# A change to a kernel

A Trainium2 kernel in raw Bass for eight cores. Each change is traced through the code before it is run; then its result is given, and at the end why.

## The inputs

From the reference program:

~~~python
D_MODEL = 2048
BATCH = 1
SEQ = 512
DEPTH = 1
MIX_WIDTH = D_MODEL
GLA_HEADS = 4
GLA_DV = MIX_WIDTH // 2 // GLA_HEADS
GLA_DK = GLA_DV // 2
GLA_RANK = 16
GLA_TAU = 16.0
GLA_CHUNK = 64
ATT_HEADS = 16
ATT_HD = (MIX_WIDTH - GLA_HEADS * GLA_DV) // ATT_HEADS
DILATED_PATTERNS = ((128, 1), (512, 4), (2048, 16))
PEER_NKEYS = 128
PEER_EXPERTS = PEER_NKEYS * PEER_NKEYS
PEER_HEADS = 8
PEER_TOPK = 16
PEER_DQ = 256
PEER_TOKEN_BLOCK = 64
EPS = 1e-6
NEG = -1e30
GLA_QK = GLA_HEADS * GLA_DK
GLA_V = GLA_HEADS * GLA_DV
ATT_W = ATT_HEADS * ATT_HD
IN_SPLITS = (GLA_QK, GLA_QK, GLA_V, GLA_V, GLA_RANK, GLA_RANK, ATT_W, ATT_W, ATT_W)
IN_WIDTH = sum(IN_SPLITS)
kernel_name = "hymba_gla_dilated_peer_encoder"
_drawn_inputs = setup_inputs
def setup_inputs(seed: int = 0) -> dict:
    key = jax.random.key(seed)
    ks = jax.random.split(key, 20)
    nrm = lambda k, shape, scale: jax.random.normal(k, shape, jnp.float32) * scale
    L = DEPTH
    return {
        "x": nrm(ks[0], (BATCH, SEQ, D_MODEL), 1.0),
        "norm1_g": 1.0 + nrm(ks[1], (L, D_MODEL), 0.02),
        "w_in": nrm(ks[2], (L, D_MODEL, IN_WIDTH), D_MODEL ** -0.5),
        "gla_gate_up_f": nrm(ks[3], (L, GLA_RANK, GLA_QK), GLA_RANK ** -0.5),
        "gla_gate_bias_f": nrm(ks[4], (L, GLA_QK), 0.1),
        "gla_gate_up_b": nrm(ks[5], (L, GLA_RANK, GLA_QK), GLA_RANK ** -0.5),
        "gla_gate_bias_b": nrm(ks[6], (L, GLA_QK), 0.1),
        "gla_norm_g": 1.0 + nrm(ks[7], (L, GLA_DV), 0.02),
        "att_norm_g": 1.0 + nrm(ks[8], (L, ATT_W), 0.02),
        "w_out": nrm(ks[9], (L, MIX_WIDTH, D_MODEL), MIX_WIDTH ** -0.5),
        "norm2_g": 1.0 + nrm(ks[10], (L, D_MODEL), 0.02),
        "peer_w_q": nrm(ks[11], (L, D_MODEL, PEER_HEADS * PEER_DQ), D_MODEL ** -0.5),
        "peer_sub_keys": nrm(ks[12], (L, PEER_HEADS, 2, PEER_NKEYS, PEER_DQ // 2), (PEER_DQ // 2) ** -0.5),
        "peer_u": nrm(ks[13], (L, PEER_EXPERTS, D_MODEL), D_MODEL ** -0.5),
        "peer_v": nrm(ks[14], (L, PEER_EXPERTS, D_MODEL), 0.5),
        "final_norm_g": 1.0 + nrm(ks[15], (D_MODEL,), 0.02),
    }
def setup_inputs(seed=0):
    import zlib
    import numpy as np
    out = dict(_drawn_inputs(seed))
    spreads = {}
    factors = {}
    for name, (base, spread) in spreads.items():
        noise = np.random.default_rng([zlib.crc32(name.encode()), seed]).standard_normal(out[name].shape)
        drawn = base * np.exp(spread * noise) if base else spread * noise
        out[name] = __import__('jax').numpy.asarray(drawn.astype(out[name].dtype))
    for name, factor in factors.items():
        out[name] = (out[name] * factor).astype(out[name].dtype)
    return out
~~~

## The kernel

This version passes the check below. Parts that the changes do not touch are left out, as marked.

~~~python
from contextlib import ExitStack
import concourse.bass as bass
import numpy as np
from concourse import mybir
F32 = mybir.dt.float32
F32R = mybir.dt.float32r
U32 = mybir.dt.uint32
ALU = mybir.AluOpType
ACT = mybir.ActivationFunctionType
AX = mybir.AxisListType
CORES = 8
P = 128
# ... lines 13 to 16 left out
OWN = T // CORES
D = 2048
KD = D // P
HEADS, DK, DV, RANK = 4, 128, 256, 16
DVT = DV // P
ATT_HEADS, HD = 16, 64
PAIRS = ATT_HEADS // 2
NKEYS, PEER_HEADS, TOPK = 128, 8, 16
# ... lines 25 to 30 left out
QUARTER = 4
XT = KD // QUARTER
LAST = QUARTER - 1
# ... lines 34 to 45 left out
M_OG, M_OA, M_Q = places("og"), places("oa"), places("q")[0]
H_END = M_OA[-1]
SPLIT = sorted([M_GATE, *M_GK, *M_AK, *M_AB, *M_XT, *M_AV[0], *M_AV[1]])
LOADS = ([("w", 0)] + [(what, i) for i in range(1, XT) for what in ("w", "x")]
# ... lines 50 to 53 left out
HEAD_BLOCKS = PEER_HEADS // 2
K_ORDER = (0, 2, 1, 3)
TURN_Q = (M_Q + LAST,) + tuple(min(M_Q + 4 * b + 4, NTILES - 1) for b in range(1, HEAD_BLOCKS))
KEY_Q = (M_Q + LAST,) + tuple(min(M_Q + 4 * b + 5, NTILES - 1) for b in range(1, HEAD_BLOCKS))
# ... lines 58 to 64 stand in the diff
N2_BANKS = (6, 7, 0, 1)
GATHERS = [("u", r) for r in range(TOPK)]
for _r in range(ROUNDS - TOPK):
    GATHERS += [("v", _r), ("u", _r + TOPK)]
GATHERS += [("v", _r) for _r in range(ROUNDS - TOPK, ROUNDS)]
# ... lines 70 to 75 left out
C_BACK = C_COUNT + TOPK
# ... lines 77 to 86 left out
def bank_of(m):
    if m >= M_Q:
        return 2 + (m - M_Q) // 4 % 2
    for job, bank in zip(OWN_JOBS, OWN_BANKS):
        if m in job:
            return bank
    for job, bank in zip(M_GV, (5, 4)):
# ... lines 94 to 105 left out
FIRST_GATHER = len(LOADS)
RING = 9
# ... lines 108 to 111 left out
FIRST_ONCE = FIRST_PART + len(PARTS)
# ... lines 113 to 115 left out
FREE_AFTER = {RING: M_AB[2], RING + 1: M_AB[2], RING + 2: M_AB[3], RING + 3: M_AB[3], PART_0: M_AB[0], PART_4: M_AB[0],
# ... lines 117 to 124 left out
def all_places():
    free, found = [(-1, p) for p in range(RING)] + [(m, p) for p, m in FREE_AFTER.items()], []
# ... lines 127 to 134 left out
def place_of(n):
    return PLACES[n]
def load_before(n):
    return next((i for i in range(n - 1, -1, -1) if place_of(i) == place_of(n)), None)
def uses(n):
    first = FIRST_GATHER if n >= FIRST_GATHER else 1
    return sum(place_of(i) == place_of(n) for i in range(first, n + 1))
class Chain:
    def __init__(self, eng, sem):
        self.eng, self.sem, self.n = eng, sem, 0
    def __call__(self, ins):
        self.after(self.mark(ins))
    def mark(self, ins):
        self.n += 1
        ins.then_inc(self.sem, 1)
        return self.n
    def after(self, n):
        self.eng.wait_ge(self.sem, n)
def layer(nc, x_first, x_t, x_tok, x_own, weights, gate_w, peer_u, peer_v, sub_keys, table, gate_up, gate_mask, gate_add, scan_mask, dist, count,
          gain_f, out):
    with ExitStack() as ctx:
        def sb(name, shape, dt=F32):
            return ctx.enter_context(nc.sbuf_tensor(name, shape, dt))
        def sem(name):
            return ctx.enter_context(nc.semaphore(name))
        psum = ctx.enter_context(nc.psum_tensor("psum", [P, 8, T], F32))
# ... lines 161 to 202 left out
        at = work[0:OWN, 5888:6144].rearrange("p (b d q) -> p b d q", b=2, d=2)
# ... lines 204 to 221 left out
        keys = late[:, 4096:6144].rearrange("p (n k) -> p n k", k=NKEYS)
# ... lines 223 to 230 left out
        def tk(n, width=256):
            return after_own[:, 256 * n:256 * n + width] if n < 4 else after_values[:, 1024 + 256 * n:1024 + 256 * n + width]
        tk_in, tk_cut = [tk(n).rearrange("p (c k) -> p c k", c=2) for n in (0, 1)]
        pair_sum, pair_cut = tk(2), tk(3)
        picked = tk(4, 512).rearrange("p (c a b) -> p c a b", a=TOPK, b=TOPK)
        tiny = tk(6).rearrange("p (n k) -> p n k", k=TOPK)
        val, idx, idx_f = tiny[:, 0:2], tiny[:, 2:4].bitcast(U32), tiny[:, 4:6]
        top, place, place_2, place_f = tiny[:, 6], tiny[:, 8].bitcast(U32), tiny[:, 9:11].bitcast(U32), tiny[:, 11:13]
        sel, expert_f = tiny[:, 13:15], tiny[:, 15]
        q_t = tk(7)
        experts = tk(8)[:, 0:ROUNDS].bitcast(U32)
        gates, dots, weight, gelu = [tk(8)[:, 64 * n:64 * n + 64] for n in (1, 2, 3)] + [tk(9)[:, 0:64]]
# ... lines 243 to 249 stand in the diff
        s_gather = [sem(f"s_gather{n}") for n in range(FIRST_ONCE)]
        s_first_x, s_first_w = [[sem(f"{name}{i}") for i in range(2)] for name in ("s_first_x", "s_first_w")]
        s_first_hi, s_first_lo = sem("s_first_hi"), sem("s_first_lo")
        s_w_hi, s_w_lo, s_tile_done = sem("s_w_hi"), sem("s_w_lo"), sem("s_tile_done")
        s_table, s_gate_tables, s_att_tables, s_late_tables = [sem(n) for n in (
            "s_table", "s_gate_tables", "s_att_tables", "s_late_tables")]
        s_ones, s_act_hi, s_act_lo, s_own_x = sem("s_ones"), sem("s_act_hi"), sem("s_act_lo"), sem("s_own_x")
        s_x_square, s_x_added, s_r_sums, s_inverse, s_rms, s_r_twice = [sem(n) for n in (
            "s_x_square", "s_x_added", "s_r_sums", "s_inverse", "s_rms", "s_r_twice")]
        s_vector_step, s_scalar_step, s_pool_step = sem("s_vector_step"), sem("s_scalar_step"), sem("s_pool_step")
        s_rows_taken, s_turned, s_gq, s_gr, s_silu, s_aq_zero, s_aq = [sem(n) for n in (
            "s_rows_taken", "s_turned", "s_gq", "s_gr", "s_silu", "s_aq_zero", "s_aq")]
        s_gate_taken, s_ext, s_z, s_gate_log, s_la, s_cum, s_decay = [sem(n) for n in (
            "s_gate_taken", "s_ext", "s_z", "s_gate_log", "s_la", "s_cum", "s_decay")]
        s_v_rows, s_decayed, s_scores, s_at_copied, s_at_masked = [sem(n) for n in (
            "s_v_rows", "s_decayed", "s_scores", "s_at_copied", "s_at_masked")]
        s_weighed, s_mix, s_mix_hi, s_mix_lo, s_half_mixed, s_mixed = [sem(n) for n in (
            "s_weighed", "s_mix", "s_mix_hi", "s_mix_lo", "s_half_mixed", "s_mixed")]
        s_head_square, s_head_inverse, s_head_rms, s_gla_y = [sem(n) for n in (
            "s_head_square", "s_head_inverse", "s_head_rms", "s_gla_y")]
        s_ak_taken, s_logits, s_biased, s_max, s_probs, s_probs_turned, s_counted, s_prob_sum = [sem(n) for n in (
            "s_ak_taken", "s_logits", "s_biased", "s_max", "s_probs", "s_probs_turned", "s_counted", "s_prob_sum")]
        s_values, s_y_gained, s_y_att = sem("s_values"), sem("s_y_gained"), sem("s_y_att")
        s_att_square, s_att_sum, s_att_inverse, s_att_rms, s_att_out = [sem(n) for n in (
            "s_att_square", "s_att_sum", "s_att_inverse", "s_att_rms", "s_att_out")]
        s_residual, s_h_part, s_h_rows, s_h_turned, s_h_summed, s_h_gain, s_h_square, s_square_folded, s_n2_turned = [sem(n) for n in (
# ... lines 276 to 282 stand in the diff
        s_x2_square, s_x2_folded, s_f_inverse, s_f_rms, s_final, s_final_2, s_gained, s_gain_f, s_gain_spread, s_gain_rows, s_out = [sem(n) for n in (
            "s_x2_square", "s_x2_folded", "s_f_inverse", "s_f_rms", "s_final", "s_final_2", "s_gained", "s_gain_f", "s_gain_spread", "s_gain_rows", "s_out")]
        block = ctx.enter_context(nc.Block())
        def landed(eng, n):
# ... lines 287 to 294 stand in the diff
                part = (*PARTS, *ONCE_PARTS)[p - FIRST_PART]
                return late[:, D * part:D * (part + 1)]
            return ring[:, p] if p < RING else ring_more[:, FREED[p - RING]]
        def features(i):
            return x_first_t[:, KD:KD + D] if i == 0 else buffer(turn_of_features(i))
        def gains_of(k):
            return x_first_t[:, k:k + 1]
        def place_free(eng, n):
            last = load_before(n)
            if last is None:
                if n >= RING:
                    eng.wait_ge(s_tile_done, FREE_AFTER[place_of(n)] + 1)
            elif last < FIRST_GATHER:
                what, m = LOADS[last]
                if what == "x":
                    eng.wait_ge(s_act_lo, QUARTER * (m + 1))
                    eng.wait_ge(s_x_square, m + 1)
                elif m == 0:
                    eng.wait_ge(s_first_lo, QUARTER)
                elif m in SPLIT:
                    eng.wait_ge(s_w_lo, SPLIT.index(m))
                else:
                    eng.wait_ge(s_tile_done, m + 1)
            else:
                what, r = GATHERS[last - FIRST_GATHER]
                eng.wait_ge(s_dot if what == "u" else s_v_round, r + 1)
        @block.sync
        def _(sp):
            for i in range(2):
                c, w = slice(FIRST_HALF * i, FIRST_HALF + D // 2 * i), slice(D // 2 * i, D // 2 * (i + 1))
                sp.dma_start(x_first_t[:, c], x_first[:, c]).then_inc(s_first_x[i], 16)
                sp.dma_start(buffer(0)[:, w], weights[0, :, w]).then_inc(s_first_w[i], 16)
            for n in range(1, FIRST_GATHER):
                place_free(sp, n)
# ... lines 329 to 331 left out
                elif m in M_XT:
                    src = x_tok[M_XT.index(m)]
# ... lines 334 to 341 stand in the diff
            sp.dma_start(out[:, 0:BLOCK], x_out[:, 0:BLOCK]).then_inc(s_out, 16)
            sp.wait_ge(s_out, 32)
        @block.gpsimd
        def _(pool):
            link = Chain(pool, s_pool_step)
            pool.wait_ge(s_act_lo, QUARTER)
# ... lines 348 to 353 left out
            nc.gpsimd.tensor_tensor(own_x[:, :, :], act_hi[:, :, 0:OWN].bitcast(F32), act_lo[:, :, 0:OWN].bitcast(F32), ALU.add).then_inc(s_own_x, 1)
            for h in range(HEADS):
                pool.wait_ge(s_at_copied, 2 * (h + 1))
                for b in range(2):
                    for d in range(2):
                        nc.gpsimd.affine_select(out=at[:, b, d], in_=at[:, b, d], compare_op=ALU.is_ge, fill=0.0, base=-1 if b > d else 0,
# ... lines 360 to 365 left out
            for n, a in enumerate(POOL_SUMS):
# ... lines 367 to 370 left out
                if n:
                    pool.wait_ge(s_values, POOL_SUMS[n - 1] + 1)
# ... lines 373 to 392 stand in the diff
        @block.scalar
        def _(eng):
            link = Chain(eng, s_scalar_step)
            def split(m):
                n, w = turn_of(m), SPLIT.index(m)
# ... lines 398 to 400 left out
                nc.scalar.copy(w_hi[:, w % 2], buffer(n)).then_inc(s_w_hi, 1)
# ... lines 402 to 412 left out
            def value_rows(b):
                eng.wait_ge(s_rms, 1)
                eng.wait_ge(s_tile_done, M_AV[b][-1] + 1)
                for s in range(AT):
                    nc.scalar.activation(vbuf[:, HALF_VALUES * b + BLOCK * s:HALF_VALUES * b + BLOCK * (s + 1)], psum[:, s], ACT.Copy, scale=r_tok[:, s:s + 1]).then_inc(s_v_rows, 1)
            def gate_logs(h):
# ... lines 419 to 424 left out
                nc.scalar.activation(la, la, ACT.Ln, bias=1.0).then_inc(s_gate_log, 1)
            def gate_exps(h):
# ... lines 427 to 431 left out
                for d in range(2):
                    block = in_time(decay[:, n, T * d:T * d + P])
                    link.mark(nc.scalar.activation(grow[:, d], block, ACT.Exp, bias=mid[:, n, 0, d:d + 1], scale=-1.0 / TAU))
                    last = link.mark(nc.scalar.activation(q_local[:, d], in_time(decay[:, n, T * d:T * d + P])[:, 0], ACT.Exp, bias=mid[:, n, 1, d:d + 1], scale=1.0 / TAU))
                link.after(last)
                nc.scalar.activation(decay[:, n], decay[:, n], ACT.Exp, scale=1.0 / TAU).then_inc(s_decay, 1)
            def copy_at(h):
# ... lines 439 to 443 left out
                for b in range(2):
                    nc.scalar.activation(at[:, b], psum[0:OWN, HEAD_BANKS[h], HALF * b:HALF * b + P].rearrange("p (d q) -> p d q", q=OWN),
                                         ACT.Copy, scale=r_twice[0:OWN, 2 * b:2 * b + 1]).then_inc(s_at_copied, 1)
# ... lines 447 to 449 left out
            def head_squares(b):
                eng.wait_ge(s_tile_done, M_GV[b][-1] + 1)
                eng.wait_ge(s_turned, len(OWN_JOBS) + b)
                nc.scalar.activation(rows[:, 256:512], psum[:, bank_of(M_GV[b][0]), 0:DV], ACT.Square,
                                     accum_out=g_r[:, b:b + 1]).then_inc(s_head_square, 1)
            def head_rows(b):
                root(g_r[:, b:b + 1], s_head_inverse, b + 1, s_head_rms)
                eng.wait_ge(s_head_rms, b + 1)
                nc.scalar.activation(rows[:, 0:256], psum[:, bank_of(M_GV[b][0]), 0:DV], ACT.Copy, scale=g_r[:, b:b + 1]).then_inc(s_rows_taken, 1)
# ... lines 459 to 467 stand in the diff
                nc.scalar.activation(sq, features(i), ACT.Square).then_inc(s_x_square, 1)
            def features_hi(k):
                nc.scalar.activation(act_hi[:, k], features(k // QUARTER)[:, BLOCK * (k % QUARTER):BLOCK * (k % QUARTER + 1)],
                                     ACT.Copy, scale=gains_of(k)).then_inc(s_act_hi, 1)
            eng.wait_ge(s_ones, 1)
            nc.scalar.activation(a_r, ones[:, 0:1], ACT.Copy)
            for n in range(2):
# ... lines 475 to 478 left out
                for i in (2 * n, 2 * n + 1):
                    c = slice(BLOCK * i, BLOCK * (i + 1))
                    nc.scalar.copy(w_hi[:, 0, c], buffer(0)[:, c]).then_inc(s_first_hi, 1)
            eng.dma_start(const[:, :], table).then_inc(s_table, 16)
            for i in range(1, XT):
                split(i)
                landed(eng, turn_of_features(i))
                for k in range(QUARTER * i, QUARTER * (i + 1)):
# ... lines 487 to 541 left out
            for i in range(1, QUARTER):
# ... lines 543 to 546 left out
            for i in range(2):
# ... lines 548 to 550 left out
                nc.scalar.activation(junk, h_rows[:, BLOCK * i:BLOCK * (i + 1)], ACT.Square, accum_out=ss[:, i:i + 1]).then_inc(s_h_square, 1)
            eng.wait_ge(s_turned, len(OWN_JOBS) + 2)
            for e in range(2):
                c, to = slice(256 * e, 256 * (e + 1)), slice(P * e, P * (e + 1))
                eng.wait_ge(s_tile_done, M_Q + 2 * e + 2)
                nc.scalar.copy(rows[:, c], psum[:, FIRST_BANKS[e], c]).then_inc(s_q_rows, 1)
                eng.wait_ge(s_q_turned, e + 1)
# ... lines 558 to 581 stand in the diff
            for i in range(2):
                eng.wait_ge(s_gain_spread, i + 1)
                nc.scalar.copy(gain_f_t[:, BLOCK * i:BLOCK * (i + 1)], psum[:, 2 + i]).then_inc(s_gain_rows, 1)
            eng.wait_ge(s_n2_rms, 1)
            nc.scalar.activation(unused_root, r2, ACT.Sqrt)
            for i in range(2):
# ... lines 588 to 590 left out
                nc.scalar.activation(junk, psum[:, H_BANKS[i]], ACT.Square, accum_out=ss_f[:, i:i + 1]).then_inc(s_x2_square, 1)
# ... lines 592 to 594 left out
            nc.scalar.activation(x_out[:, BLOCK:2 * BLOCK], x_out[:, BLOCK:2 * BLOCK], ACT.Copy, scale=r_f).then_inc(s_final_2, 1)
# ... lines 596 to 598 left out
        def _(pe):
            def parts(m, columns):
                return [w[:, SPLIT.index(m) % 2].rearrange("p (k c) -> p k c", c=columns) for w in (w_hi, w_lo)]
# ... lines 602 to 662 left out
            def own_tile(m, first, last_part, features, bank, tokens):
                landed(pe, turn_of(m))
                tile_in = buffer(turn_of(m)).rearrange("p (k c) -> p k c", c=BLOCK)
                for i in range(QUARTER):
                    half = i % 2
# ... lines 668 to 694 left out
            def before(m):
# ... lines 696 to 730 left out
                elif m in M_OA:
                    if m == M_OA[0]:
                        pe.wait_ge(s_ak_taken, 2)
                    pe.wait_ge(s_y_gained, M_OA.index(m) + 1)
                elif m > M_Q + 4 and (m - M_Q) % 4 == 0:
                    pe.wait_ge(s_q_rows, (m - M_Q) // 4)
            def between(m, k):
                if m == M_GATE and k == 2:
                    sum_squares()
                elif m == M_GK[0] and k == 6:
                    z(0)
                elif m == M_GK[1] and k == 3:
# ... lines 743 to 812 left out
            def tile(m):
                if m in SPLIT[1:]:
                    pe.wait_ge(s_w_lo, SPLIT.index(m))
# ... lines 816 to 833 left out
                else:
# ... lines 835 to 840 left out
                    for job, bank in zip(OWN_JOBS, OWN_BANKS):
                        if m in job:
                            q = job.index(m)
                            own_tile(m, q == 0, q == LAST, q, bank, lambda k: own_x[:, k])
            def first_queries(m, t):
                landed(pe, turn_of(m))
                e, part = t // 2, t % 2
                tile_in = buffer(turn_of(m)).rearrange("p (k c) -> p k c", c=256)
                for n, k in enumerate(FIRST_FEATURES[part]):
# ... lines 850 to 853 left out
                    half = n % 2
                    last = nc.tensor.matmul(psum[OWN * half:OWN * (half + 1), FIRST_BANKS[e], 256 * e:256 * (e + 1)], h_gain[:, k], tile_in[:, n],
                                            start=(part == 0 and n < 2), stop=(part == 1 and n >= 6))
                last.then_inc(s_tile_done, 1)
            def turn_first(e):
                pe.wait_ge(s_q_rows, e + 1)
                for a in (2 * e, 2 * e + 1):
                    last = nc.tensor.matmul(psum[:, FOLD_BANKS[e], OWN * a:OWN * (a + 1)], rows[:, P * a:P * (a + 1)], fold[:, 0:OWN], start=True, stop=True)
                last.then_inc(s_q_turned, 1)
            def first_scores(e):
                pe.wait_ge(s_q_t, e + 1)
# ... lines 865 to 872 stand in the diff
                nc.tensor.matmul(psum[:, 5], ones[:, :], sq_sum, start=True, stop=True).then_inc(s_r_sums, 1)
            def turn(j):
# ... lines 875 to 881 left out
            def z(h):
# ... lines 883 to 885 left out
                c = slice(DK * h, DK * (h + 1))
# ... lines 887 to 914 left out
            def pair_c(a):
# ... lines 916 to 925 left out
                halves = [slice(HD * e, HD * (e + 1)) for e in range(2)]
# ... lines 927 to 929 left out
                if a in POOL_SUMS:
                    pe.wait_ge(s_prob_sum, POOL_SUMS.index(a) + 1)
# ... lines 932 to 962 left out
            for m in range(NTILES):
                tile(m)
                after(m)
                if m == M_Q + 2:
                    first_scores(0)
                elif m == M_Q + LAST:
# ... lines 969 to 972 left out
                for b in range(1, HEAD_BLOCKS):
                    if m == TURN_Q[b]:
                        pe.wait_ge(s_q_rows, b + 2)
                        pe.wait_ge(s_q_t, b + 1)
                        if b == 1:
                            pe.wait_ge(s_n2_inverse, 1)
                        folded(psum[:, 4]).then_inc(s_q_turned, 1)
                    if m == KEY_Q[b]:
                        pe.wait_ge(s_q_t, b + 2)
# ... lines 982 to 988 stand in the diff
                        last.then_inc(s_key_scores, 1)
                if m == KEY_Q[0] + 1:
# ... lines 991 to 1002 left out
            for g, (what, r) in enumerate(GATHERS):
                if what != "v":
                    continue
                b, k = divmod(r, TOPK)
# ... lines 1007 to 1009 left out
                v_rows = buffer(FIRST_GATHER + g)
# ... lines 1011 to 1020 left out
        def _(dve):
            link = Chain(dve, s_vector_step)
            def rest(m):
                w = SPLIT.index(m)
                dve.wait_ge(s_w_hi, w)
                if m == M_GATE:
                    raw, hi = [v.rearrange("p (k c) -> p k c", c=P) for v in (buffer(turn_of(m)), w_hi[:, w % 2])]
                    for c in (16, 48):
                        last = nc.vector.tensor_tensor(hi[:, :, c:c + 16], raw[:, :, c:c + 16], hi[:, :, c:c + 16].bitcast(F32), ALU.subtract)
                        link.mark(last) if c == 16 else last.then_inc(s_w_lo, 1)
                    return
                nc.vector.tensor_tensor(w_lo[:, w % 2], buffer(turn_of(m)), w_hi[:, w % 2].bitcast(F32), ALU.subtract).then_inc(s_w_lo, 1)
# ... lines 1033 to 1088 left out
            def mix_of(h):
                dve.wait_ge(s_at_masked, 4 * (h + 1))
                nc.vector.tensor_tensor(mix[0:OWN, 0:3:2], at[:, :, 0], at[:, :, 1], ALU.add).then_inc(s_mix, 1)
# ... lines 1092 to 1103 left out
            def add_squares(i):
# ... lines 1105 to 1109 left out
                else:
                    last = nc.vector.tensor_tensor(sq_sum, sq[:, 0:T], sq[:, T:2 * T], ALU.add)
                last.then_inc(s_x_added, 1)
                dve.wait_ge(s_x_added, i + 1)
            def features_lo(k):
                dve.wait_ge(s_act_hi, k + 1)
                nc.vector.scalar_tensor_tensor(
                    out=act_lo[:, k], in0=features(k // QUARTER)[:, BLOCK * (k % QUARTER):BLOCK * (k % QUARTER + 1)],
                    scalar=gains_of(k), in1=act_hi[:, k].bitcast(F32), op0=ALU.mult, op1=ALU.subtract).then_inc(s_act_lo, 1)
            for n in range(2):
# ... lines 1120 to 1123 left out
                for i in (2 * n, 2 * n + 1):
                    dve.wait_ge(s_first_hi, i + 1)
                    c = slice(BLOCK * i, BLOCK * (i + 1))
                    nc.vector.tensor_tensor(w_lo[:, 0, c], buffer(0)[:, c], w_hi[:, 0, c].bitcast(F32), ALU.subtract).then_inc(s_first_lo, 1)
            for i in range(1, XT):
                rest(i)
                for k in range(QUARTER * i, QUARTER * (i + 1)):
                    features_lo(k)
                add_squares(i - 1)
            def apart():
# ... lines 1134 to 1143 stand in the diff
                link.after(last)
            def next_eight(searches):
                removed, found = [], []
                for values, cut, best, where in searches:
                    apart()
                    removed.append(link.mark(nc.vector.match_replace(cut, best[:, 0:EIGHT], values, LOW)))
                for (values, cut, best, where), n in zip(searches, removed):
                    link.after(n)
                    apart()
                    found.append(link.mark(nc.vector.max(best[:, EIGHT:TOPK], cut)))
                for (values, cut, best, where), n in zip(searches, found):
                    link.after(n)
# ... lines 1156 to 1200 stand in the diff
                apart()
                link(nc.vector.match_replace(pair_cut, top[:, 0:EIGHT], pair_sum, LOW))
                apart()
# ... lines 1204 to 1216 stand in the diff
                nc.vector.tensor_tensor(h_gain[:, k:k + 4], psum[:, 6 + i].rearrange("p (f e q) -> p f e q", e=2, q=OWN)[:, :, e],
                                        across(const[:, C_N2 + k:C_N2 + k + 4], OWN), ALU.mult).then_inc(s_h_gain, 1)
            def gr_rows(b):
# ... lines 1220 to 1222 left out
            def mixed_rows(j):
                for i in range(2):
                    dve.wait_ge(s_tile_done, M_XT[j] + 1) if i else dve.wait_ge(s_half_mixed, j + 1)
                    k = QUARTER * j + 2 * i
# ... lines 1227 to 1232 left out
            def gla_out(b):
                dve.wait_ge(s_turned, len(OWN_JOBS) + b + 1)
                dve.wait_ge(s_silu, 1)
                for t in range(DVT):
# ... lines 1237 to 1240 left out
                    link.mark(last) if t == 0 else last.then_inc(s_gla_y, 1)
# ... lines 1242 to 1251 left out
            def bias(a):
# ... lines 1253 to 1257 left out
                nc.vector.scalar_tensor_tensor(out=prob[a % 2], in0=dist_t, scalar=const[:, C_SLOPE + a:C_SLOPE + a + 1], in1=psum[:, 6, 0:SEEN],
                                               op0=ALU.mult, op1=ALU.add).then_inc(s_biased, 1)
                dve.wait_ge(s_biased, a + 1)
                nc.vector.tensor_reduce(negmax[:, a % 2:a % 2 + 1], prob[a % 2], AX.X, ALU.max, negate=True).then_inc(s_max, 1)
            def count_probs(a):
# ... lines 1263 to 1265 left out
                nc.vector.tensor_tensor(prob_t[a % 2].rearrange("p (s e q) -> p s e q", e=2, q=OWN),
                                        psum[:, 7, 0:SEEN].rearrange("p (s e q) -> p s e q", e=2, q=OWN),
                                        count_t.unsqueeze(2).broadcast_to([P, AT, 2, OWN]), ALU.mult).then_inc(s_counted, 1)
            def values(a):
# ... lines 1270 to 1306 left out
            nc.vector.tensor_tensor(ext, ext, gadd, ALU.add).then_inc(s_ext, 1)
# ... lines 1308 to 1388 left out
            values(5)
            count_probs(6)
            values(6)
            count_probs(7)
            values(7)
            dve.wait_ge(s_tile_done, M_OG[-1] + 1)
            dve.wait_ge(s_residual, 16)
            for i in range(2):
                part = x_res[:, BLOCK * i:BLOCK * (i + 1)]
                nc.vector.tensor_tensor(part, psum[:, H_BANKS[i]], part, ALU.add).then_inc(s_h_part, 1)
# ... lines 1399 to 1402 left out
            for i in range(2):
                dve.wait_ge(s_tile_done, H_END + 1) if i else dve.wait_ge(s_att_out, 1)
                c = slice(BLOCK * i, BLOCK * (i + 1))
                nc.vector.scalar_tensor_tensor(out=h_rows[:, c], in0=psum[:, ATT_BANKS[i]], scalar=a_r, in1=x_res[:, c],
                                               op0=ALU.mult, op1=ALU.add).then_inc(s_h_rows, 1)
# ... lines 1408 to 1410 left out
            for b in range(2):
                route(b)
# ... lines 1413 to 1430 stand in the diff
                nc.vector.tensor_tensor(spread[:, b % 2], fold[:, 0:OWN].unsqueeze(1).broadcast_to([P, TOPK, OWN]),
                                        across(weight[:, c16], OWN), ALU.mult).then_inc(s_spread, 1)
            dve.wait_ge(s_gain_rows, 2)
            for i in range(2):
                c = slice(BLOCK * i, BLOCK * (i + 1))
# ... lines 1436 to 1445 left out
def quarter_tiles(w):
    n = w.shape[1] // BLOCK
    return w.reshape(4, QUARTER, P, n, BLOCK).transpose(3, 0, 2, 1, 4).reshape(n, 4, P, D)
def weight_tiles(a):
    w_in = a["w_in"][0]
    qk, vg, att = HEADS * DK, HEADS * DV, ATT_HEADS * HD
    at = np.cumsum([0, qk, qk, vg, vg, RANK, RANK, att, att, att])
    gq, gk, gv, gr, gf, gb, aq, ak, av = [w_in[:, at[n]:at[n + 1]] for n in range(9)]
# ... lines 1454 to 1468 left out
def core_tables(core, a):
    place, odd = core // 2, core % 2
# ... lines 1471 to 1473 left out
    before = start - 2 * np.arange(1, pairs_before + 1)
# ... lines 1475 to 1483 left out
    earlier, after = local < start, local >= start + BLOCK_TOKENS
# ... lines 1485 to 1489 left out
    at = 2 * HEADS * DK + 2 * HEADS * DV
# ... lines 1491 to 1520 left out
def layout(a):
# ... lines 1522 to 1525 left out
    half = np.eye(OWN, dtype=np.float32)
# ... lines 1527 to 1532 left out
        order, earlier, later, back, own = core_tables(c, a)
# ... lines 1534 to 1558 left out
~~~

## The check

Each version is built for the chip and then run in the instruction-level simulator with its race detector on. The run must end, and the outputs must be finite and agree with the reference within bounds. A version can fail by a data race, a semaphore race, a deadlock, NaN or inf, wrong values, a read of memory that it has not written, or a refusal by the build. The simulator fills memory that was never written with NaN and refuses most reads of bytes that still belong to an earlier tile.

## Change 1, to the kernel above

~~~diff
--- before.py
+++ after.py
@@ -58,7 +58,7 @@
 WARM_UP = 2
 FIRST_FEATURES = ((0, 1, 2, 3, 8, 9, 10, 11), (4, 5, 6, 7, 12, 13, 14, 15))
 FIRST_BANKS, FOLD_BANKS = (2, 7), (4, 6)
-EARLY_DOTS = 4
+EARLY_DOTS = (4, 8)
 EIGHT = TOPK // 2
 ROUNDS = HEAD_BLOCKS * TOPK
 H_BANKS, ATT_BANKS = (0, 1), (2, 3)
@@ -243,7 +243,8 @@
         top_exp = tk(9)[:, 64:64 + ROUNDS]
         count_up = const[:, C_COUNT:C_COUNT + TOPK]
         small = tk(9)[:, 192:208]
-        lower = tk(9)[0:OWN, 208:208 + EIGHT].bitcast(U32)
+        def exp_of(n):
+            return tk(9)[:, 208:224] if n == 0 else top_exp[:, TOPK * (n - 1):TOPK * n]
         ss, r2, tk_neg, tk_sum, tk_inv = small[:, 0:2], small[:, 4:5], small[:, 5:6], small[:, 6:7], small[:, 7:8]
         ss_f, r_f, unused_root = small[:, 8:10], small[:, 12:13], small[:, 13:14]
         s_raw = [sem(f"s_raw{n}") for n in range(SLOTS)]
@@ -276,7 +277,6 @@
             "s_residual", "s_h_part", "s_h_rows", "s_h_turned", "s_h_summed", "s_h_gain", "s_h_square", "s_square_folded", "s_n2_turned")]
         s_n2_inverse, s_n2_rms, s_n2, s_q_rows, s_q_turned, s_q_t, s_key_scores, s_key_taken = [sem(n) for n in (
             "s_n2_inverse", "s_n2_rms", "s_n2", "s_q_rows", "s_q_turned", "s_q_t", "s_key_scores", "s_key_taken")]
-        s_lower = sem("s_lower")
         s_apart, s_top, s_top_exp, s_experts, s_gates = [sem(n) for n in (
             "s_apart", "s_top", "s_top_exp", "s_experts", "s_gates")]
         s_dot, s_gelu, s_spread, s_v_round = [sem(n) for n in ("s_dot", "s_gelu", "s_spread", "s_v_round")]
@@ -287,8 +287,7 @@
             eng.wait_ge(s_raw[place_of(n)], 16 * uses(n))
         def gathered(eng, g):
             n = FIRST_GATHER + g
-            halves = sum(place_of(FIRST_GATHER + i) == place_of(n) for i in range(EIGHT))
-            eng.wait_ge(s_gather[place_of(n)], 16 * (uses(n) + halves))
+            eng.wait_ge(s_gather[place_of(n)], 16 * uses(n))
         def buffer(n):
             p = place_of(n)
             if p >= FIRST_PART:
@@ -334,8 +333,6 @@
                 else:
                     src = gate_w if m == M_GATE else weights[m - sum(t < m for t in (M_GATE, *M_XT))]
                 sp.dma_start(buffer(n), src).then_inc(s_raw[place_of(n)], 16)
-            sp.wait_ge(s_experts, 2)
-            sp.dma_start(lower, experts[OWN:P, 0:EIGHT]).then_inc(s_lower, 16)
             sp.wait_ge(s_tile_done, NTILES)
             sp.dma_start(gain_row, gain_f).then_inc(s_gain_f, 16)
             sp.wait_ge(s_final, 1)
@@ -373,20 +370,9 @@
                 p = prob_t[a % 2]
                 link(nc.gpsimd.tensor_tensor(prob_sum, p[:, 0:P], p[:, P:2 * P], ALU.add))
                 nc.gpsimd.tensor_tensor(prob_sum, prob_sum, p[:, 2 * P:3 * P], ALU.add).then_inc(s_prob_sum, 1)
-            for e in range(2):
-                on = slice(OWN * e, OWN * (e + 1))
-                pool.wait_ge(s_lower, 16) if e else pool.wait_ge(s_experts, 1)
-                for r in range(EIGHT):
-                    n = FIRST_GATHER + r
-                    if e == 0:
-                        place_free(pool, n)
-                    chosen = (experts[0:OWN, r:r + 1], lower[:, r:r + 1])[e]
-                    pool.indirect_dma_start(buffer(n)[on], None, peer_u, bass.IndirectOffsetOnAxis(chosen, 0)).then_inc(s_gather[place_of(n)], 16)
             for g, (what, r) in enumerate(GATHERS):
                 n = FIRST_GATHER + g
-                if g < EIGHT:
-                    continue
-                pool.wait_ge(s_experts, r // EIGHT + 2)
+                pool.wait_ge(s_experts, r // 4 + 1 if r < TOPK else r // EIGHT + 3)
                 place_free(pool, n)
                 pool.indirect_dma_start(buffer(n), None, peer_u if what == "u" else peer_v,
                                         bass.IndirectOffsetOnAxis(experts[:, r:r + 1], 0)).then_inc(s_gather[place_of(n)], 16)
@@ -459,9 +445,9 @@
             def exps(a):
                 eng.wait_ge(s_max, a + 1)
                 nc.scalar.activation(prob[a % 2], prob[a % 2], ACT.Exp, bias=negmax[:, a % 2:a % 2 + 1]).then_inc(s_probs, 1)
-            def top_exps(b):
-                eng.wait_ge(s_top, b + 1)
-                nc.scalar.activation(top_exp[:, TOPK * b:TOPK * (b + 1)], top, ACT.Exp, bias=tk_neg, scale=r2, accum_out=tk_sum).then_inc(s_top_exp, 1)
+            def top_exps(n):
+                eng.wait_ge(s_top, n + 1)
+                nc.scalar.activation(exp_of(n), top, ACT.Exp, bias=tk_neg, scale=r2, accum_out=tk_sum).then_inc(s_top_exp, 1)
             def squares(i):
                 if i:
                     eng.wait_ge(s_x_added, i)
@@ -558,24 +544,27 @@
                 nc.scalar.copy(q_t[:, to], psum[:, FOLD_BANKS[e], to]).then_inc(s_q_t, 1)
             root(r2, s_n2_inverse, 1, s_n2_rms)
             eng.wait_ge(s_n2_rms, 1)
+            top_exps(0)
             for j in range(4):
                 eng.wait_ge(s_n2_turned, j + 1)
                 nc.scalar.activation(n2[:, BLOCK * j:BLOCK * (j + 1)], psum[:, N2_BANKS[j]], ACT.Copy, scale=r2).then_inc(s_n2, 1)
+            top_exps(1)
             for m in range(M_Q + QUARTER, NTILES):
                 for b in range(1, HEAD_BLOCKS):
                     if m == M_Q + 4 * b + LAST:
                         eng.wait_ge(s_tile_done, m + 1)
                         eng.wait_ge(s_q_turned, b + 1)
                         nc.scalar.copy(rows[:, :], psum[:, bank_of(M_Q + 4 * b)]).then_inc(s_q_rows, 1)
-                        if b < 3:
-                            top_exps(b - 1)
                     if m == TURN_Q[b]:
                         eng.wait_ge(s_q_turned, b + 2)
                         eng.wait_ge(s_key_scores, b + 1)
                         nc.scalar.copy(q_t, psum[:, 4, 0:256]).then_inc(s_q_t, 1)
             for b in range(HEAD_BLOCKS):
-                if b < 2:
-                    top_exps(2 + b)
+                if b == 0:
+                    top_exps(2)
+                    top_exps(3)
+                elif b == 1:
+                    top_exps(4)
                 c = slice(TOPK * b, TOPK * (b + 1))
                 eng.wait_ge(s_dot, TOPK * (b + 1))
                 nc.scalar.activation(gelu[:, c], dots[:, c], ACT.Gelu).then_inc(s_gelu, 1)
@@ -865,8 +854,10 @@
                 if e == 0:
                     pe.wait_ge(s_late_tables, 16)
                 for c in range(2):
-                    last = nc.tensor.matmul(psum[OWN * e:OWN * (e + 1), 5, NKEYS * c:NKEYS * (c + 1)],
-                                            q_t[:, OWN * (2 * e + c):OWN * (2 * e + c + 1)], keys[:, 2 * e + c], start=True, stop=True)
+                    to = 256 * e + NKEYS * c
+                    for half in range(2):
+                        last = nc.tensor.matmul(psum[OWN * half:OWN * (half + 1), 5, to:to + NKEYS],
+                                                q_t[:, OWN * (2 * e + c):OWN * (2 * e + c + 1)], keys[:, 2 * e + c], start=True, stop=True)
                 last.then_inc(s_key_scores, 1)
             def sum_squares():
                 pe.wait_ge(s_x_added, XT)
@@ -982,7 +973,7 @@
                         pe.wait_ge(s_key_taken, b)
                         for e in range(2):
                             for c in range(2):
-                                to = 256 * (b % 2) + NKEYS * c
+                                to = 256 * ((b + 1) % 2) + NKEYS * c
                                 last = nc.tensor.matmul(psum[OWN * e:OWN * (e + 1), 5, to:to + NKEYS],
                                                         q_t[:, OWN * (2 * e + c):OWN * (2 * e + c + 1)], keys[:, 2 * (2 * b + e) + c],
                                                         start=True, stop=True)
@@ -1134,10 +1125,10 @@
                 dve.sem_inc(s_apart, 1)
             def best_eight(searches):
                 found = []
-                for values, best, where in searches:
+                for values, cut, best, where in searches:
                     apart()
                     found.append(link.mark(nc.vector.max(best[:, 0:EIGHT], values)))
-                for (values, best, where), n in zip(searches, found):
+                for (values, cut, best, where), n in zip(searches, found):
                     link.after(n)
                     apart()
                     last = link.mark(nc.vector.max_index(where[:, 0:EIGHT], best[:, 0:EIGHT], values))
@@ -1156,45 +1147,47 @@
                     apart()
                     last = link.mark(nc.vector.max_index(where[:, EIGHT:TOPK], best[:, EIGHT:TOPK], cut))
                 link.after(last)
-            def expert_ids(b, c, on):
-                c8, n, lanes = slice(EIGHT * c, EIGHT * (c + 1)), EIGHT * (c + 1), on.stop - on.start
-                link.mark(nc.vector.tensor_single_scalar(place_2[on, 0, c8], place[on, c8], 3 + c, ALU.logical_shift_right))
-                link(nc.vector.tensor_single_scalar(place_2[on, 1, c8], place[on, c8], n - 1, ALU.bitwise_and))
-                by_place = [lanes, 2, EIGHT, n]
-                link(nc.vector.tensor_tensor(picked[on, :, c8, 0:n], place_2[on, :, c8].unsqueeze(3).broadcast_to(by_place),
-                                             count_up[on, 0:n].unsqueeze(1).unsqueeze(1).broadcast_to(by_place), ALU.is_equal))
-                link(nc.vector.tensor_tensor(picked[on, :, c8, 0:n], picked[on, :, c8, 0:n], idx[on, :, 0:n].unsqueeze(2).broadcast_to(by_place), ALU.mult))
-                link(nc.vector.tensor_reduce(sel[on, :, c8], picked[on, :, c8, 0:n], AX.X, ALU.add))
-                nc.vector.scalar_tensor_tensor(out=experts[on, TOPK * b + EIGHT * c:TOPK * b + EIGHT * (c + 1)], in0=sel[on, 0, c8], scalar=float(NKEYS),
-                                               in1=sel[on, 1, c8], op0=ALU.mult, op1=ALU.add).then_inc(s_experts, 1)
-            def first_eight(b, on):
-                lanes = on.stop - on.start
-                scores_of = psum[on, 5, 256 * (b % 2):256 * (b % 2) + 256].rearrange("p (c k) -> p c k", c=2)
-                best_eight([(scores_of[:, c], val[on, c], idx[on, c]) for c in range(2)])
-                few = pair_cut[on, 0:EIGHT * EIGHT]
-                link(nc.vector.tensor_tensor(few.rearrange("p (a b) -> p a b", b=EIGHT), val[on, 0, 0:EIGHT].unsqueeze(2).broadcast_to([lanes, EIGHT, EIGHT]),
-                                             val[on, 1, 0:EIGHT].unsqueeze(1).broadcast_to([lanes, EIGHT, EIGHT]), ALU.add))
-                if b:
-                    dve.wait_ge(s_top_exp, b)
+            def expert_ids(n, c):
+                c8, among = slice(EIGHT * c, EIGHT * (c + 1)), EIGHT * (c + 1)
+                link.mark(nc.vector.tensor_single_scalar(place_2[:, 0, c8], place[:, c8], 3 + c, ALU.logical_shift_right))
+                link(nc.vector.tensor_single_scalar(place_2[:, 1, c8], place[:, c8], among - 1, ALU.bitwise_and))
+                by_place = [P, 2, EIGHT, among]
+                link(nc.vector.tensor_tensor(picked[:, :, c8, 0:among], place_2[:, :, c8].unsqueeze(3).broadcast_to(by_place),
+                                             count_up[:, 0:among].unsqueeze(1).unsqueeze(1).broadcast_to(by_place), ALU.is_equal))
+                link(nc.vector.tensor_tensor(picked[:, :, c8, 0:among], picked[:, :, c8, 0:among], idx[:, :, 0:among].unsqueeze(2).broadcast_to(by_place), ALU.mult))
+                link(nc.vector.tensor_reduce(sel[:, :, c8], picked[:, :, c8, 0:among], AX.X, ALU.add))
+                if n >= 2:
+                    c8_out = slice(TOPK * (n - 1) + EIGHT * c, TOPK * (n - 1) + EIGHT * (c + 1))
+                    nc.vector.scalar_tensor_tensor(out=experts[:, c8_out], in0=sel[:, 0, c8], scalar=float(NKEYS), in1=sel[:, 1, c8],
+                                                   op0=ALU.mult, op1=ALU.add).then_inc(s_experts, 1)
+                else:
+                    for half in range(2):
+                        on, ranks, to = lanes_of(n, c, half)
+                        last = nc.vector.scalar_tensor_tensor(out=experts[on, to], in0=sel[on, 0, ranks], scalar=float(NKEYS), in1=sel[on, 1, ranks],
+                                                              op0=ALU.mult, op1=ALU.add)
+                        last.then_inc(s_experts, 1) if half else link.mark(last)
+            def lanes_of(n, c, half):
+                at, to = EIGHT * c + 4 * half, EIGHT * n + 4 * c
+                return slice(OWN * half, OWN * (half + 1)), slice(at, at + 4), slice(to, to + 4)
+            def route(n):
+                dve.wait_ge(s_key_scores, n + 1)
+                scores_of = psum[:, 5, 256 * (n % 2):256 * (n % 2) + 256].rearrange("p (c k) -> p c k", c=2)
+                best_eight([(scores_of[:, c], tk_cut[:, c], val[:, c], idx[:, c]) for c in range(2)])
+                few = pair_cut[:, 0:EIGHT * EIGHT]
+                link(nc.vector.tensor_tensor(few.rearrange("p (a b) -> p a b", b=EIGHT), val[:, 0, 0:EIGHT].unsqueeze(2).broadcast_to([P, EIGHT, EIGHT]),
+                                             val[:, 1, 0:EIGHT].unsqueeze(1).broadcast_to([P, EIGHT, EIGHT]), ALU.add))
+                if n:
+                    dve.wait_ge(s_top_exp, n)
                 apart()
-                link(nc.vector.max(top[on, 0:EIGHT], few))
+                link(nc.vector.max(top[:, 0:EIGHT], few))
                 apart()
-                link(nc.vector.max_index(place[on, 0:EIGHT], top[on, 0:EIGHT], few))
-                expert_ids(b, 0, on)
-            def route(b):
-                c16 = slice(TOPK * b, TOPK * (b + 1))
-                if b:
-                    dve.wait_ge(s_key_scores, b + 2)
-                    first_eight(b, slice(0, P))
-                else:
-                    for e in range(2):
-                        dve.wait_ge(s_key_scores, e + 1)
-                        first_eight(0, slice(OWN * e, OWN * (e + 1)))
+                link(nc.vector.max_index(place[:, 0:EIGHT], top[:, 0:EIGHT], few))
+                expert_ids(n, 0)
+                if n == 0:
                     dve.wait_ge(s_square_folded, 1)
                     inverse(psum[:, 4, BLOCK - 1:BLOCK], D, r2, s_n2_inverse)
-                scores_of = psum[:, 5, 256 * (b % 2):256 * (b % 2) + 256].rearrange("p (c k) -> p c k", c=2)
                 nc.vector.tensor_copy(tk_in, scores_of).then_inc(s_key_taken, 1)
-                dve.wait_ge(s_key_taken, b + 1)
+                dve.wait_ge(s_key_taken, n + 1)
                 next_eight([(tk_in[:, c], tk_cut[:, c], val[:, c], idx[:, c]) for c in range(2)])
                 link(nc.vector.tensor_tensor(pair_sum.rearrange("p (a b) -> p a b", b=TOPK), val[:, 0].unsqueeze(2).broadcast_to([P, TOPK, TOPK]),
                                              val[:, 1].unsqueeze(1).broadcast_to([P, TOPK, TOPK]), ALU.add))
@@ -1204,13 +1197,20 @@
                 link(nc.vector.max(top[:, EIGHT:TOPK], pair_cut))
                 apart()
                 link(nc.vector.max_index(place[:, EIGHT:TOPK], top[:, EIGHT:TOPK], pair_cut))
-                expert_ids(b, 1, slice(0, P))
-                if b == 0:
+                expert_ids(n, 1)
+                if n == 0:
                     dve.wait_ge(s_n2_rms, 1)
                 nc.vector.tensor_scalar(tk_neg, top[:, 0:1], -1.0, r2, ALU.mult, ALU.mult).then_inc(s_top, 1)
-                dve.wait_ge(s_top_exp, b + 1)
+                dve.wait_ge(s_top_exp, n + 1)
                 link(nc.vector.reciprocal(tk_inv, tk_sum))
-                nc.vector.tensor_scalar(gates[:, c16], top_exp[:, c16], tk_inv, None, ALU.mult).then_inc(s_gates, 1)
+                if n >= 2:
+                    nc.vector.tensor_scalar(gates[:, TOPK * (n - 1):TOPK * n], exp_of(n), tk_inv, None, ALU.mult).then_inc(s_gates, 1)
+                    return
+                for c in range(2):
+                    for half in range(2):
+                        on, ranks, to = lanes_of(n, c, half)
+                        last = nc.vector.tensor_scalar(gates[on, to], exp_of(n)[on, ranks], tk_inv[on], None, ALU.mult)
+                        last.then_inc(s_gates, 1) if c and half else link.mark(last)
             def gained_h(i, e):
                 dve.wait_ge(s_h_turned, i + 1)
                 k = 8 * e + 4 * i
@@ -1413,18 +1413,18 @@
             dve.wait_ge(s_n2, 4)
             for b in range(HEAD_BLOCKS):
                 if b == 1:
-                    route(3)
+                    route(4)
                 for g, (what, r) in enumerate(GATHERS):
                     if what == "u" and r // TOPK == b:
-                        if r == EARLY_DOTS:
-                            route(2)
+                        if r in EARLY_DOTS:
+                            route(2 + EARLY_DOTS.index(r))
                         gathered(dve, g)
                         row = buffer(FIRST_GATHER + g)
                         nc.vector.scalar_tensor_tensor(out=row, in0=row, scalar=1.0, in1=n2, op0=ALU.mult, op1=ALU.mult,
                                                        accum_out=dots[:, r:r + 1]).then_inc(s_dot, 1)
                 c16 = slice(TOPK * b, TOPK * (b + 1))
                 dve.wait_ge(s_gelu, b + 1)
-                dve.wait_ge(s_gates, b + 1)
+                dve.wait_ge(s_gates, b + 2)
                 link(nc.vector.tensor_tensor(weight[:, c16], gelu[:, c16], gates[:, c16], ALU.mult))
                 if b >= 2:
                     dve.wait_ge(s_v_round, TOPK * (b - 1))
~~~

### Trace

1. Hunks in order.
- `EARLY_DOTS` becomes `(4, 8)`.
- `lower` goes. `exp_of(n)` is added: `tk(9)[:, 208:224]` for n = 0, else a slice of `top_exp`.
- `s_lower` goes.
- `gathered` waits `16 * uses(n)`.
- SP loses the copy of `experts[OWN:P]`.
- Pool: one gather per round, with a new `s_experts` threshold.
- Scalar: `top_exps(n)`, now called five times.
- PE: `first_scores(e)` writes both partition halves of bank 5, at column 256*e.
- PE: block b writes bank 5 at column `256 * ((b + 1) % 2)`.
- Vector: `best_eight`, `expert_ids`, `lanes_of` and `route(n)` are rewritten for n = 0 to 4.
- Vector's last loop: `route(4)`, `route(2 + EARLY_DOTS.index(r))`, `s_gates` at `b + 2`.

2. Are `experts` filled before they are gathered? For n = 0, `lanes_of` gives c=0 half 0 ranks 0:4, half 1 ranks 4:8, both to columns 0:4. With c=1, ranks 8:12 and 12:16 go to 4:8. For n = 1 the columns are 8:12 and 12:16. All 128 partitions of columns 0:16 are thus written. Increments of `s_experts`: 1 to 4 for columns 0:4, 4:8, 8:12, 12:16. Pool waits `r // 4 + 1`: r=0 gives 1, r=7 gives 2, r=15 gives 4. Route 2 writes 16:24 and 24:32 (counts 5, 6), and `r // EIGHT + 3` gives 5 at r=16, 6 at r=24, 9 at r=48, 10 at r=63. These agree.

3. Does the half-0 write, only marked, land before the half-1 increment? Both are Vector instructions, and the Trainium skill states that VectorE's queue is strict FIFO. The later instruction's increment stands after the earlier one. Closed.

4. `gathered`: each gather now adds 16 once to its place, and the split halves are gone, so `16 * uses(n)` is the full count. SP's removed wait served only the removed copy. Closed.

5. Exponentials and gates. `exp_of(1)` is columns 0:16 of `top_exp`, `exp_of(4)` is 48:64, and `exp_of(0)` is 208:224 of a 256-wide region, beside `small` at 192:208. Gates take the same `on, ranks, to` as experts, so each gate meets its expert. `tk_inv[on]` and `exp_of(n)[on, ranks]` start on the same partition. `s_gates` rises once per route: block 0 needs 2, block 1 needs 3, block 3 needs 5, which is `b + 2`. Summing over both partition halves covers sixteen ranks of each of two heads per token, as before. Values close.

6. Can the moved `top_exps` deadlock? Scalar does `root(r2...)`, then `top_exps(0)`, which waits `s_top` 1. `route(0)` reaches it with `s_key_scores` 1 and `s_n2_rms`, both earlier. `route(1)` needs `s_top_exp` 1 and `s_key_scores` 2, then raises `s_top` 2. `route(2)` waits `s_top_exp` 2, which is given before the tile loop on Scalar, and its own exponential 3 comes after that loop. The loop's last `eng.wait_ge(s_key_scores, b + 1)`, b=3, is 4, which needs `s_key_taken` 2 on PE. PE's last block needs 3, raised by `route(2)` before its `s_top`. `route(3)` comes at r=8 and `top_exps(3)` before the first gelu; `route(4)` and `top_exps(4)` match. No cycle is seen in printed lines.

7. Score counts. `first_scores(0)`, `first_scores(1)`, then b=1, 2, 3 raise `s_key_scores` to 1 to 5. `route(n)` waits `n + 1` and reads column `256 * (n % 2)`. Block b is route b+1, so the columns agree. By address, b=1 overwrites columns 0:256 after `pe.wait_ge(s_key_taken, b)` = 1, when route 0 has copied them; b=2 overwrites 256:512 after 2. No byte is overwritten too soon.

8. Bank 5 by bank and quadrant. Could PE write it while Vector reads it? The Trainium skill's PSUM page says any two engines on one bank × quadrant at once collide, different columns included, while different quadrants are clean.
- Before: `first_scores(1)` wrote partitions 64:128 while Vector could read only 0:64 for e=0. That was different quadrants. Each later block waited `s_key_taken` b, meaning that the previous route (b-1) had finished with the bank, and the next route waited for those new scores.
- After: `route(0)` starts at `s_key_scores` 1 and reads `psum[:, 5, 0:256]` on all 128 partitions through `max`, `max_index` and, later, `tensor_copy(tk_in, scores_of)`. `first_scores(1)` writes `psum[OWN * half:OWN * (half + 1), 5, 256:512]` for both halves. Its printed wait is `pe.wait_ge(s_q_t, e + 1)` = 2, raised by Scalar from PE's and Scalar's own work; Vector's `s_key_taken` does not appear in it. The call site is left out.

9. Does anything else order that pair? The lines around `M_Q + LAST` are left out, so a wait there cannot be excluded. The next pair has its waits printed. Block b=1 waits `s_q_t` 3 and `s_key_taken` 1, then writes bank 5, columns 0:256, on all partitions. `route(1)` starts its reads at `s_key_scores` 2, already present from `first_scores(1)`, and reads columns 256:512 up to the copy that makes `s_key_taken` 2. Between counts 1 and 2, PE may write and Vector may read the same bank and quadrants. `s_q_t` 3 follows Scalar's `top_exps(1)` in program order: the row copy for b=1 stands after `top_exps(1)`, which waits `s_top` 2, raised at the end of `route(1)`. So b=1 is in fact ordered after route 1's reads. This corrects the suspicion for b=1.

10. b=2: it waits `s_key_taken` 2, writes columns 256:512, and needs `s_q_t` 4. Scalar's copy for that waits no `top_exps(2)`, since that call is after the loop. `route(2)` reads columns 0:256 after `s_key_scores` 3. Nothing makes PE wait for `s_key_taken` 3 before writing b=2. `route(2)` comes at r=4, after four gathered rows, so overlap depends on time, but it is unordered. b=3 waits `s_key_taken` 3 while `route(3)`'s reads of columns 256:512 end only at 4: again unordered.

11. Does the code elsewhere respect this rule? `pe.wait_ge(s_n2_inverse, 1)` before `folded(psum[:, 4])` keeps PE off bank 4 while Vector reads its column 511, and `FIRST_BANKS` and `FOLD_BANKS` give each half its own bank. This fits a guard by bank.

12. Forecast: indices, counts and thresholds close, and no deadlock shows. The first fault met is the bank 5 conflict: `route(0)` reading all partitions against `first_scores(1)` writing all partitions, with blocks 2 and 3 repeating it against routes 2 and 3. The expected failure is a data race of the bank-conflict kind.

Verdict before the run: it fails with a data race (chance of passing: 14 in 100).

### Result

The version failed with a data race.

~~~text
PsumBankConflict: PSUM bank conflict (core 0): PE WRITE(psum) and the earlier DVE READ(psum) both use PSUM bank 5, partitions 0-31, and nothing orders them: the earlier instruction is DVE instruction #285 and engine PE is only synchronized with DVE instructions through #281.
Prior Instruction I-4064 : DVE MaxIndex out=[dt.uint32@vbuf_set+2608:[[3584, 128], [1, 8]]] in=[dt.float32@vbuf_set+2576:[[3584, 128], [1, 8]], dt.float32@psum_set+2688:[[4096, 128], [1, 128]]]  update:S[s_vector_step]++1
Current Instruction I-3011 :  PE Matmult wait:S[s_q_t]>=2 out=[dt.float32@psum_set+2816:[[4096, 64], [1, 128]]] in=[dt.float32@late_set+4352:[[16384, 128], [1, 128]], dt.float32@vbuf_set+2944:[[3584, 128], [1, 64]]] start_tensor_calc=True stop_tensor_calc=True tile_size=(128, 64) tile_position=(0, 0) 
~~~

## Trying a fix

Step 8, with step 10 for later blocks: `I-3011` is `first_scores(1)`, ordered only by `s_q_t` 2; `I-4064` is a `max_index` of `route(0)`. Every score writer needs the preceding route's copy, raised before `s_square_folded` is awaited, which PE may supply later.

~~~diff
--- before.py
+++ after.py
@@ -854,4 +854,6 @@
                 if e == 0:
                     pe.wait_ge(s_late_tables, 16)
+                else:
+                    pe.wait_ge(s_key_taken, 1)
                 for c in range(2):
                     to = 256 * e + NKEYS * c
@@ -971,5 +973,5 @@
                     if m == KEY_Q[b]:
                         pe.wait_ge(s_q_t, b + 2)
-                        pe.wait_ge(s_key_taken, b)
+                        pe.wait_ge(s_key_taken, b + 1)
                         for e in range(2):
                             for c in range(2):
@@ -1184,9 +1186,9 @@
                 link(nc.vector.max_index(place[:, 0:EIGHT], top[:, 0:EIGHT], few))
                 expert_ids(n, 0)
+                nc.vector.tensor_copy(tk_in, scores_of).then_inc(s_key_taken, 1)
+                dve.wait_ge(s_key_taken, n + 1)
                 if n == 0:
                     dve.wait_ge(s_square_folded, 1)
                     inverse(psum[:, 4, BLOCK - 1:BLOCK], D, r2, s_n2_inverse)
-                nc.vector.tensor_copy(tk_in, scores_of).then_inc(s_key_taken, 1)
-                dve.wait_ge(s_key_taken, n + 1)
                 next_eight([(tk_in[:, c], tk_cut[:, c], val[:, c], idx[:, c]) for c in range(2)])
                 link(nc.vector.tensor_tensor(pair_sum.rearrange("p (a b) -> p a b", b=TOPK), val[:, 0].unsqueeze(2).broadcast_to([P, TOPK, TOPK]),
~~~

Each new score write follows the last bank 5 read of the preceding route. Count 3 needs four gathered rows and count 4 needs eight; with at least nine ring places, early gathers likely need no tile that PE has yet to reach. Scalar reaches `top_exps(2)` before PE needs count 4. The remaining risks are a gather place freed too late, earlier use of `tk_in`'s space, and a hidden second fault. A pass is more likely than not. Chance of passing: 76 in 100.

The patched version passed the check.

The run confirms that the three hunks together pass; none was tested alone, and the version was not run on a chip. The patch cures the fault and gives up overlap: the second scores wait for `route(0)`'s copy, block 2's for four gathered rows. "Every score writer" is too wide: `first_scores(0)` has no preceding route. Count 2 at block 1 was already implied, as step 9 shows. The nine ring places are printed as `RING = 9`; that the early gathers need no tile which PE has yet to reach is a guess, since the lines that give out the places are partly left out.

## Why change 1 failed

The rule that decides is step 8's, from the Trainium skill's PSUM page: two engines must be ordered per bank × quadrant, whatever the columns. Before the change, the split by `OWN * e` kept the second scores' write and the first search in different quadrants. On a chip the search could go wrong where the two overlap in time: the page measures a collision error and mostly wrong data for readers in such collisions (not run here).

The trace in hindsight. The forecast was right, by the right cause; step 8 decided it.

Step 8's call site, and step 9's doubt about the lines around `M_Q + LAST`, rested on left-out code; the message settles that no wait there orders the pair. Step 10's second fault, blocks 2 and 3 against routes 2 and 3, recounts correctly, but no message showed it. The patched version removes it, since `b + 1` asks for 3 and 4.

Step 3 closes on strict FIFO. Its conclusion holds: half 1's increment stands after half 0's write.

To carry over. When a change widens a PSUM read or write from half the partitions to all of them, recheck every engine pair per bank × quadrant, even where the columns differ. Ask which wait, not which column range, now separates the PE write from the Vector read.
